# A change to a kernel

A Trainium2 kernel in Tile for eight cores. Each change is traced through the code before it is run; then its result is given, and at the end why.

## The inputs

From the reference program:

~~~python
D_MODEL = 1024
BATCH = 1
SEQ = 2048
DEPTH = 1
HEAD_DIM = 64
FOX_HEADS = 8
SB_HEADS = 4
POOL_GROUPS = 4
POOL_WINDOWS = (2, 4, 8, 16)
POOL_GROUP_DIM = 64
FOX_W = FOX_HEADS * HEAD_DIM
SB_W = SB_HEADS * HEAD_DIM
POOL_W = POOL_GROUPS * POOL_GROUP_DIM
D_MIX = FOX_W + POOL_W + SB_W
Q_BLOCK = 128
EPS = 1e-6
NEG = -1e30
IN_SPLITS = (
    FOX_W, FOX_W, FOX_W, FOX_W,
    FOX_HEADS,
    POOL_W, POOL_W,
    SB_W, SB_W, SB_W, SB_W,
)
D_IN = sum(IN_SPLITS)
kernel_name = "hybrid_fox_pool_stickbreak_parallel_heads"
_drawn_inputs = setup_float32
def setup_float32(seed: int = 0) -> dict:
    key = jax.random.key(0)
    ks = jax.random.split(key, 10)
    x = jax.random.normal(ks[0], (BATCH, SEQ, D_MODEL), jnp.float32)
    norm_g = 1.0 + 0.02 * jax.random.normal(ks[1], (DEPTH, D_MODEL), jnp.float32)
    w_in = jax.random.normal(ks[2], (DEPTH, D_MODEL, D_IN), jnp.float32) * D_MODEL ** -0.5
    b_f = jax.random.uniform(ks[3], (DEPTH, FOX_HEADS), jnp.float32, 1.0, 4.0)
    q_norm_g = 1.0 + 0.02 * jax.random.normal(ks[4], (DEPTH, HEAD_DIM), jnp.float32)
    k_norm_g = 1.0 + 0.02 * jax.random.normal(ks[5], (DEPTH, HEAD_DIM), jnp.float32)
    w_pool = jax.random.normal(ks[6], (DEPTH, POOL_GROUPS, POOL_GROUP_DIM, POOL_GROUP_DIM), jnp.float32) * POOL_GROUP_DIM ** -0.5
    pool_scale = 1.0 + 0.02 * jax.random.normal(ks[7], (DEPTH, POOL_W), jnp.float32)
    w_out = jax.random.normal(ks[8], (DEPTH, D_MIX, D_MODEL), jnp.float32) * D_MIX ** -0.5
    return {"x": x, "norm_g": norm_g, "w_in": w_in, "b_f": b_f, "q_norm_g": q_norm_g,
            "k_norm_g": k_norm_g, "w_pool": w_pool, "pool_scale": pool_scale, "w_out": w_out}
def setup_float32(seed=0):
    import zlib
    import numpy as np
    out = dict(_drawn_inputs(seed))
    spreads = {}
    factors = {'norm_g': 5.034, 'q_norm_g': 8.0, 'k_norm_g': 8.0, 'pool_scale': 8.0}
    for name, (base, spread) in spreads.items():
        noise = np.random.default_rng([zlib.crc32(name.encode()), seed]).standard_normal(out[name].shape)
        drawn = base * np.exp(spread * noise) if base else spread * noise
        out[name] = __import__('jax').numpy.asarray(drawn.astype(out[name].dtype))
    for name, factor in factors.items():
        out[name] = (out[name] * factor).astype(out[name].dtype)
    return out
def setup_inputs():
    return {k: jnp.asarray(v).astype(jnp.bfloat16) for k, v in setup_float32(0).items()}
~~~

## The kernel

This version passes the check below. Lines that stand in the diff are not repeated here, as marked.

~~~python
from contextlib import ExitStack
import numpy as np
import ml_dtypes
import concourse.bass as bass
from concourse import mybir
AF = mybir.ActivationFunctionType
ALU = mybir.AluOpType
AX = mybir.AxisListType
BF = mybir.dt.bfloat16
F32 = mybir.dt.float32
GROUPS = [list(range(8))]
NEG = -30000.0
def input_shard_spec():
    return {
        "b_f": (None, ("core_a", "core_b", "hbm")),
        "w_pool": (None, ("core_a", "core_b"), None, "hbm"),
        "pool_scale": (None, ("core_a", "core_b", "hbm")),
    }
def _bf(a):
    return np.ascontiguousarray(a.astype(ml_dtypes.bfloat16))
def _consts():
    i = np.arange(128)
    ident = np.eye(128)
    neg_kq = np.where(i[:, None] <= i[None, :], 0.0, NEG)
    neg_qk = neg_kq.T
    tri_ex = np.where(i[:, None] > i[None, :], -1.0, 0.0)
    neg_ones = -np.ones((128, 128))
    c_all = np.concatenate([neg_kq, neg_qk, tri_ex, neg_ones], axis=1)
    s_, t_, b_ = (v.reshape(-1) for v in np.meshgrid(np.arange(8), np.arange(2), np.arange(8), indexing="ij"))
    sbm = []
    for r in range(8):
        q = 128 * t_ + 16 * s_ + 2 * b_ + (r % 2)
        sbm.append(np.concatenate([np.where(128 * d + i[:, None] < q[None, :], 0.0, NEG) for d in range(2)]
                                  + [np.full((128, 128), NEG)], axis=1))
    sbm = np.stack(sbm)
    bands = []
    for r in range(8):
        w = 2 ** (r // 2 + 1)
        q = i[None, :]
        j = i[:, None]
        cur = np.where((q - j >= 0) & (q - j < w), 1.0 / w, 0.0) - ident
        prv = np.where((q + 128 - j) < w, 1.0 / w, 0.0)
        cnt = np.minimum(q + 1, w)
        first = np.where((q - j >= 0) & (q - j < w), 1.0 / cnt, 0.0) - ident
        bands.append(np.concatenate([cur, prv, first], axis=1))
    tri_f = np.where(i[:, None] <= i[None, :], 1.0, 0.0)
    ones_f = np.ones((128, 128))
    f = np.concatenate([tri_f, ones_f], axis=1).astype(np.float32)
    return _bf(ident), _bf(c_all), _bf(sbm), _bf(np.stack(bands)), f
# ... lines 50 to 104 stand in the diff
        _kernel(tc, ins, outs)
def _kernel(tc, ins, outs):
    nc = tc.nc
    x, out = ins["x"][0], outs[0][0]
    w_in, w_out = ins["w_in"][0], ins["w_out"][0]
    c_id, c_all, c_sbm, c_band, c_f = _consts()
    d_id = nc.inline_tensor(c_id, name="c_id")
    d_all = nc.inline_tensor(c_all, name="c_all")
    d_sbm = nc.inline_tensor(c_sbm, name="c_sbm")
    d_band = nc.inline_tensor(c_band, name="c_band")
    d_f = nc.inline_tensor(c_f, name="c_f")
    pid = nc.sync.partition_id()
    ppid = nc.gpsimd.partition_id()
# ... lines 118 to 126 stand in the diff
        tc.sbuf_pool(name="work", bufs=2) as wp,
    ):
        eps = cp.tile([128, 1], F32, name="eps")
        nc.vector.memset(eps[:], 1e-6)
        warm = cp.tile([128, 1], F32, name="warm")
        nc.scalar.activation(warm[:], eps[:], AF.Sqrt)
        idt = cp.tile([128, 128], BF, name="idt")
        nc.scalar.dma_start(out=idt[:], in_=d_id[:])
        ident = idt[:]
        g8 = cp.tile([8, 128], BF, name="g8")
        nc.scalar.dma_start(out=g8[:], in_=ins["norm_g"][0].rearrange("(k p) -> k p", p=128))
        xs = wj.tile([128, 2, 1024], BF, name="xs", bufs=1)
        wN = cp.tile([128, 8, 385], BF, name="wN")
        wS = cp.tile([128, 8, 192], BF, name="wS")
        wX = wj.tile([128, 8, 64], BF, name="wX", bufs=1)
        wv = w_in.rearrange("(k p) c -> p k c", p=128)
# ... lines 143 to 153 stand in the diff
        ldw(wN[:, :, 129:193], pid * 64 + 1536, 64)
        ldw(wN[:, :, 193:225], pid * 32 + 2312, 32)
        ldw(wN[:, :, 225:289], hp * 64 + 3080, 64)
        ldw(wN[:, :, 321:385], pid * 64 + 1024, 64)
        wpl = cp.tile([64, 32], BF, name="wpl")
        nc.scalar.dma_start(out=wpl[:], in_=ins["w_pool"][0, 0])
        psc = cp.tile([64, 32], BF, name="psc")
        nc.scalar.dma_start(out=psc[:], in_=ins["pool_scale"][0].partition_broadcast(64))
        bfb = cp.tile([128, 1], BF, name="bfb")
        nc.gpsimd.dma_start(out=bfb[:], in_=ins["b_f"][0].partition_broadcast(128))
        gqk = cp.tile([64, 2], BF, name="gqk")
        nc.gpsimd.dma_start(out=gqk[:, 0:1], in_=ins["q_norm_g"][0].unsqueeze(1))
        nc.gpsimd.dma_start(out=gqk[:, 1:2], in_=ins["k_norm_g"][0].unsqueeze(1))
        cst = cp.tile([128, 512], BF, name="cst")
# ... lines 168 to 173 stand in the diff
        nat = cp.tile([128, 16, 257], BF, name="nat")
        nc.gpsimd.memset(nat[:, :, 256:257], 2.0)
        qT = cp.tile([128, 2048], BF, name="qT")
        kT = cp.tile([128, 2048], BF, name="kT")
        nc.gpsimd.memset(qT[64:96, :], 1.0)
        nc.gpsimd.memset(kT[96:128, :], 1.0)
        skT = cp.tile([128, 4, 256], BF, name="skT")
        sqT = cp.tile([128, 1024], BF, name="sqT")
        gS = cp.tile([128, 8, 64], BF, name="gS")
        spt = [cp.tile([128, 4 * c + 4, 256], BF, name=f"sp{c}") for c in range(4)]
        Rt = [cp.tile([128, 4 * c + 3, 256], BF, name=f"R{c}") for c in range(4)]
        zer = cp.tile([128, 4], F32, name="zer")
        nc.vector.memset(zer[:], 0.0)
        inc_ = cp.tile([128, 16], F32, name="inc_")
        mst = cp.tile([128, 16, 32], BF, name="mst")
        nc.gpsimd.memset(mst[:], 0.0)
        wO = cp.tile([128, 8, 1024], BF, name="wO")
        xr = cp.tile([128, 4, 512], BF, name="xr")
        gT = cp.tile([128, 8], F32, name="gT")
        pg = pmisc.tile([128, 8], BF, name="pg", tag="m")
        nc.tensor.transpose(pg[:], g8[:], ident[0:8, 0:8])
        nc.vector.tensor_copy(gT[:], pg[:])
        wps = sm.tile([64, 32], BF, name="wps")
        hs = cp.tile([128, 4, 8, 64], BF, name="hs")
        hT = [cp.tile([128, 8, 8, 64], BF, name=f"hT{c}") for c in range(4)]
        wXT = wj.tile([64, 8, 128], BF, name="wXT", bufs=1)
        ss = sm.tile([128, 2], F32, name="ss")
        rs = sm.tile([128, 2], F32, name="rs")
        for j in range(2):
# ... lines 203 to 209 stand in the diff
            for q in range(2):
                nc.vector.tensor_scalar_mul(xn[:, 512 * q:512 * q + 512], xs[:, j, 512 * q:512 * q + 512], rs[:, j:j + 1])
                pt = pA.tile([128, 4, 2, 64], BF, name="pt", tag="A")
                for k in range(4):
                    nc.tensor.transpose(pt[:, k].rearrange("p h t -> p (h t)"), xn[:, (4 * q + k) * 128:(4 * q + k + 1) * 128], ident)
                pts.append(pt)
            for h in range(2):
                for q in range(2):
                    nc.vector.tensor_tensor(hs[:, 2 * j + h, 4 * q:4 * q + 4, :], pts[q][:, :, h, :],
                                            gT[:, 4 * q:4 * q + 4].unsqueeze(2).to_broadcast([128, 4, 64]), ALU.mult)
# ... lines 220 to 225 stand in the diff
                    nc.tensor.transpose(ptx[:, k, :], wX[:, k, :], ident)
                nc.vector.tensor_copy(wXT[:], ptx[:])
                nc.vector.tensor_tensor(wps[:], wpl[:], psc[:], ALU.mult)
                pw = pmisc.tile([128, 8, 32], F32, name="pw", tag="m")
                for k in range(8):
                    nc.tensor.matmul(pw[:, k, :], lhsT=wXT[:, k, :], rhs=wps[:], start=True, stop=True)
                nc.vector.tensor_copy(wN[:, :, 289:321], pw[:])
        with tc.collective(replica_groups=GROUPS, shared_outs=[t[:] for t in hT], sems=4) as cc:
            incs = []
            for c in range(4):
                incs.append(cc.remote_dma_broadcast_einops(
                    hT[c][:].rearrange("p r k t -> p r (k t)"), hs[:, c].rearrange("p k t -> p (k t)"),
                    remote_sem=cc.sems[c], repeat="R p f -> S p R f"))
            for c in range(4):
# ... lines 240 to 249 stand in the diff
        nc.gpsimd.tensor_copy(xr[0:1, 0, 0:1], hT[3][0:1, 0, 0, 0:1])
        nc.gpsimd.tensor_copy(xr[64:65, 0, 0:1], hT[3][64:65, 0, 0, 0:1])
        nc.sync.dma_start(out=wO[:], in_=w_out.rearrange("(k p) d -> p k d", p=128))
        xv = x.rearrange("(c t s a) (h d) -> c t s a h d", c=4, t=4, s=8, a=16, h=2)
        for c in range(4):
            for h in range(2):
                nc.sync.dma_start(
                    out=xr[64 * h:64 * h + 64, c, :],
                    in_=xv[c, :, bass.ds(pid, 1), :, h, :].squeeze(1),
                )
        bneg = sm.tile([128, 1], F32, name="bneg")
        nc.vector.tensor_scalar_mul(bneg[:], bfb[:], -1.0)
        gcol = cp.tile([96, 2], F32, name="gcol")
        nc.vector.memset(gcol[:], 1.0)
        nc.vector.tensor_scalar_mul(gcol[0:64, 0:1], gqk[:, 0:1], 0.125)
        nc.vector.tensor_copy(gcol[0:64, 1:2], gqk[:, 1:2])
        par = ppid % 2
        Q = {}
        def proj(c):
            hh = hT[c]
            hP = wj.tile([128, 8, 2, 8, 2, 8], BF, name="hP")
            for t in range(4):
                for r2 in range(2):
                    nc.gpsimd.tensor_copy(hP[:, :, t // 2, 4 * r2:4 * r2 + 4, t % 2, :],
                                          hh[:, 2 * t + r2, :, bass.ds(par, 32, 2)].rearrange("p k (s b) -> p k s b", s=4))
# ... lines 275 to 280 stand in the diff
                for k in range(8):
                    for cg in range(2):
                        nc.tensor.matmul(pp[64 * cg:64 * cg + 64, 0:385], lhsT=hh[:, 2 * t + cg, k, :], rhs=wN[:, k, :],
                                         start=(k == 0), stop=(k == 7), tile_position=(0, 64 * cg))
                    if k == 3:
                        yield ("u", 800, 0, 0)
                junk = sm.tile([128, 64], BF, name="junk")
                nc.scalar.activation(junk[:], pp[:, 0:64], AF.Square, accum_out=qss[:, t, 0:1])
# ... lines 289 to 295 stand in the diff
                for cg in range(2):
# ... lines 297 to 303 stand in the diff
                    nc.tensor.matmul(pq[64 * cg:64 * cg + 64, 0:128], lhsT=wS[:, k, 64:128],
                                     rhs=hP[:, k, cg].rearrange("p s t b -> p (s t b)"),
                                     start=(k == 0), stop=(k == 7), tile_position=(0, 64 * cg))
            for cg in range(2):
# ... lines 308 to 314 stand in the diff
                for k in range(8):
# ... lines 316 to 322 stand in the diff
            lf = sm.tile([128, 4], F32, name="lf")
            nc.scalar.activation(lf[:].unsqueeze(2), qk[:, :, 128:129], AF.Softplus, bias=bneg[:], scale=-1.0)
# ... lines 325 to 353 stand in the diff
                nc.tensor.transpose(ptk[0:64, 4 + t, :], qn[:, t, :], ident)
# ... lines 355 to 361 stand in the diff
            yield ("wait", f"sk{c}")
# ... lines 363 to 368 stand in the diff
                    for cg in range(2):
                        hsl = slice(64 * cg, 64 * cg + 64)
                        nc.tensor.matmul(pz[cg][:, e, :], lhsT=skT[hsl, cc, 128 * e:128 * e + 128], rhs=sqT[hsl, 256 * c:256 * c + 256],
                                         start=(e == 0), stop=True, skip_group_check=True)
                if cc == c:
                    for cg in range(2):
                        for e in range(2):
                            if cg:
                                nc.tensor.matmul(pz[cg][:, e, 0:128], lhsT=ident, rhs=sbm[:, 256:384], start=False, stop=True, skip_group_check=True)
                            nc.tensor.matmul(pz[cg][:, e, 128 * cg:128 * cg + 128], lhsT=ident, rhs=sbm[:, 128 * e:128 * e + 128],
                                             start=False, stop=True, skip_group_check=True)
                for cg in (1, 0):
                    nc.scalar.activation(sp[:, 4 * cc + 2 * cg:4 * cc + 2 * cg + 2, :], pz[cg][:], AF.Softplus)
                for kt in range(min(4 * cc + 2, nk - 2), 4 * cc - 2, -1):
                    if kt < 0:
                        continue
                    if kt == nk - 2:
# ... lines 386 to 421 stand in the diff
            i4 = slice(4 * c, 4 * c + 4)
            g = wp.tile([128, 4, 96], BF, name="g")
            gs = wp.tile([128, 2, 64], BF, name="gs")
            G[c] = (g, gs)
            th = wp.tile([128, 4, 96], BF, name="th")
            thS = wp.tile([128, 2, 64], BF, name="thS")
            nc.scalar.activation(th[:], nat[:, i4, 0:96], AF.Tanh, scale=0.5)
            nc.scalar.activation(thS[:], gS[:, 2 * c:2 * c + 2, :], AF.Tanh, scale=0.5)
            nc.vector.scalar_tensor_tensor(g[:], th[:], 1.0, nat[:, i4, 0:96], ALU.add, ALU.mult)
# ... lines 431 to 436 stand in the diff
                nc.tensor.matmul(ppl[:, t, :], lhsT=band[:, 256:384] if i == 0 else band[:, 0:128], rhs=nat[:, i, 160:192], start=True, stop=(i == 0))
                if i:
# ... lines 439 to 445 stand in the diff
            g = G[c][0]
            pv = pacc.tile([128, 4, 65], F32, name="pv", tag="a")
            pts = []
            def pvs(kt):
                for t in range(max(0, kt - 4 * c), 4):
# ... lines 451 to 456 stand in the diff
                q0 = max(0, kt - 4 * c) * 128
                nc.tensor.matmul(pP[:, q0:512], lhsT=kT[:, kt * 128:kt * 128 + 128], rhs=qT[:, 512 * c + q0:512 * c + 512],
                                 start=True, stop=True)
                if diag:
# ... lines 461 to 471 stand in the diff
            mixA = wp.tile([128, 4, 64], BF, name="mixA")
            rcp = wp.tile([128, 4], F32, name="rcp")
            nc.vector.reciprocal(rcp[:].unsqueeze(2), pv[:, :, 64:65])
            fo = wp.tile([128, 4, 64], F32, name="fo")
            nc.vector.tensor_tensor(fo[:], pv[:, :, 0:64], rcp[:].unsqueeze(2).to_broadcast([128, 4, 64]), ALU.mult)
            nc.vector.tensor_tensor(mixA[:], fo[:], g[:, :, 0:64], ALU.mult)
            yield ("u", 0, 0, 900)
            rA = wp.tile([64, 8, 64], BF, name="rA")
            with tc.collective(replica_groups=GROUPS, shared_outs=[rA[:]], sems=1) as cc:
                (s1,) = cc.sems
                i1 = cc.remote_dma_broadcast_einops(rA[:], mixA[:], remote_sem=s1, rearrange="R (S a) t c -> S (t a) R c")
                cc.wait_inc(s1, i1, acquire=[rA[:]])
            G["A", c] = rA
            yield ("set", f"A{c}")
        def stick(c):
            nk = 4 * c + 4
            gs, mixP = G[c][1:3]
            sp, R = spt[c], Rt[c]
            pa = pacc.tile([128, 2, 64], F32, name="pa", tag="a")
            ats = {}
            first = [True]
            def av(k0):
                for kt in (k0 + 1, k0):
                    for u in range(2):
                        if kt < 4 * c + 2 * u + 2:
                            nc.tensor.matmul(pa[:, u, :], lhsT=ats[k0][:, kt % 2, 128 * u:128 * u + 128], rhs=nat[:, kt, 96:160],
# ... lines 498 to 503 stand in the diff
                for kk in (1, 0):
                    kt = k0 + kk
                    nc.tensor.matmul(pB[:, kk, :], lhsT=tri_ex, rhs=sp[:, kt, :], start=True, stop=(kt == nk - 1))
                    if kt < nk - 1:
                        nc.tensor.matmul(pB[:, kk, :], lhsT=neg_ones, rhs=R[:, kt, :], start=False, stop=True)
                eb = wp.tile([128, 2, 256], BF, name="eb", bufs=3)
                nc.scalar.activation(eb[:], pB[:], AF.Exp)
# ... lines 511 to 517 stand in the diff
            yield ("lat", 1500)
            for k0 in (2, 0):
                av(k0)
            mixB = wp.tile([128, 2, 64], BF, name="mixB")
            nc.vector.scalar_tensor_tensor(mixB[:], pa[:], -0.5, gs[:], ALU.mult, ALU.mult)
            yield ("u", 250, 0, 202)
            rP = wp.tile([64, 8, 32], BF, name="rP")
            rB = wp.tile([32, 8, 64], BF, name="rB")
            with tc.collective(replica_groups=GROUPS, shared_outs=[rP[:], rB[:]], sems=2) as cc:
                s2, s3 = cc.sems
                i3 = cc.remote_dma_broadcast_einops(rP[:], mixP[:], remote_sem=s3, rearrange="R (S a) t c -> S (t a) R c")
                i2 = cc.remote_dma_broadcast_einops(rB[:], mixB[:], remote_sem=s2, rearrange="R (S v) u c -> S (u v) R c")
                cc.wait_inc(s3, i3, acquire=[rP[:]])
                cc.wait_inc(s2, i2, acquire=[rB[:]])
            G["B", c] = (rP, rB)
            yield ("set", f"B{c}")
        def outp(c):
# ... lines 535 to 541 stand in the diff
                nc.tensor.transpose(pX[:, h, :], rP[:, 4 * h:4 * h + 4, :].rearrange("p r c -> p (r c)"), ident[0:64, 0:64])
            for r in range(8):
                h, e = r // 2, r % 2
                nc.tensor.transpose(pX[64 * (h % 2):64 * (h % 2) + 64, 2 + h // 2, 32 * e:32 * e + 32], rB[:, r, :], ident[0:32, 0:32])
# ... lines 546 to 569 stand in the diff
                yield ("u", 526, 0, 0)
            os_ = wp.tile([128, 512], BF, name="os_")
            nc.vector.tensor_tensor(os_[:], po[:], xr[:, c, :], ALU.add)
            yield ("u", 0, 0, 602)
            oa = wp.tile([128, 8, 512], BF, name="oa")
            with tc.collective(replica_groups=GROUPS, shared_outs=[oa[:]], sems=1) as cc:
                (s1,) = cc.sems
                i1 = cc.remote_dma_broadcast_einops(oa[:], os_[:], remote_sem=s1, repeat="R p f -> S p R f")
                cc.wait_inc(s1, i1, acquire=[oa[:]])
            ov = out.rearrange("(c t s a) (h d) -> c h t a s d", c=4, t=4, s=8, a=16, h=2)
            for h in range(2):
                for t in range(4):
                    nc.sync.dma_start(out=ov[c, h, t], in_=oa[64 * h + 16 * t:64 * h + 16 * t + 16, :, :])
        def seq(*parts):
            for p in parts:
                yield from (p() if callable(p) else p)
        def ev(kind, name):
# ... lines 587 to 593 stand in the diff
        od.add(2, seq(late(zpass, 0), late(zpass, 1), late(zpass, 2), lambda: ev("wait", "lf2"), lambda: ev("set", "s1"),
                      lambda: ev("wait", "e1"), late(zpass, 3), lambda: ev("wait", "qk3"), lambda: ev("set", "s2")))
        od.add(3, seq(lambda: ev("wait", "s1"),
                      late(gate, 0), late(gate, 1), lambda: ev("wait", "mx0"), late(fox, 0), late(stick, 0),
                      lambda: ev("wait", "mx1"), late(fox, 1), late(stick, 1), lambda: ev("set", "e1"),
                      lambda: ev("wait", "s2"), late(gate, 2), late(gate, 3),
                      lambda: ev("wait", "mx2"), late(fox, 2), late(stick, 2), late(stick, 3),
                      lambda: ev("wait", "mx3"), late(fox, 3)))
        od.add(5, seq(*[late(maxpass, c) for c in range(4)]))
        od.add(6, seq(*[late(outp, c) for c in range(4)]))
        od.run()
~~~

## The check

Each version is built for the chip and then run in the instruction-level simulator with its race detector on. The run must end, and the outputs must be finite and agree with the reference within bounds. A version can fail by a data race, a semaphore race, a deadlock, NaN or inf, wrong values, a read of memory that it has not written, or a refusal by the build. The simulator fills memory that was never written with NaN and refuses most reads of bytes that still belong to an earlier tile. Tile gives a tile its slot at its first write; tiles of one tag take their slots in the order in which the code first writes them, while other ready work may be reordered; a deadlock over slots is found when the kernel is built. The race detector takes semaphore waits and drains, with what follows from them, as order. Queue order serves between TensorE's matmuls and transposes, except in the row-tile case below; on another engine it does not order a compute instruction's write after an earlier compute instruction's read, whatever the distance. It also counts as data races, when nothing orders them, two engines on one PSUM bank and 32-partition quadrant, reads included; two matmuls from different row tiles of one tiling mode into one bank and quadrant; and two Pool instructions in which different Q7 cores both read or both write the same 16 partitions, the cores being counted from each operand's start partition. A wait on an engine's compute instruction covers its earlier compute instructions. Most reads of SBUF or PSUM bytes last written under another tensor's name are refused, padding included.

## Change 1, to the kernel above

~~~diff
--- before.py
+++ after.py
@@ -50,55 +50,69 @@
 def _rsqrt(nc, pool, out, ss, n, scale, tag):
     I32 = mybir.dt.int32
     a = pool.tile([128, n], F32, name="rq_a", tag=tag + "a")
+    h = pool.tile([128, n], F32, name="rq_h", tag=tag + "h")
     t = pool.tile([128, n], F32, name="rq_t", tag=tag + "t")
-    nc.vector.tensor_scalar(a[:], ss, scale, 1e-6, op0=ALU.mult, op1=ALU.add)
-    nc.vector.tensor_scalar(t[:].bitcast(I32), a[:].bitcast(I32), 1, None, op0=ALU.logical_shift_right)
-    nc.vector.tensor_scalar(out.bitcast(I32), t[:].bitcast(I32), -1.0, 1597463007.0, op0=ALU.mult, op1=ALU.add)
+    nc.gpsimd.tensor_scalar(a[:], ss, scale, 1e-6, op0=ALU.mult, op1=ALU.add)
+    nc.gpsimd.tensor_scalar(t[:].bitcast(I32), a[:].bitcast(I32), 1, None, op0=ALU.logical_shift_right)
+    nc.gpsimd.tensor_scalar(out.bitcast(I32), t[:].bitcast(I32), -1.0, 1597463007.0, op0=ALU.mult, op1=ALU.add)
+    nc.gpsimd.tensor_scalar(h[:], a[:], -0.5, None, op0=ALU.mult)
     for _ in range(3):
-        nc.vector.tensor_tensor(t[:], out, out, ALU.mult)
-        nc.vector.scalar_tensor_tensor(t[:], t[:], -0.5, a[:], ALU.mult, ALU.mult)
-        nc.vector.scalar_tensor_tensor(out, t[:], 1.5, out, ALU.add, ALU.mult)
+        nc.gpsimd.tensor_tensor(t[:], out, out, ALU.mult)
+        nc.gpsimd.tensor_tensor(t[:], t[:], h[:], ALU.mult)
+        nc.gpsimd.tensor_scalar(t[:], t[:], 1.5, None, op0=ALU.add)
+        nc.gpsimd.tensor_tensor(out, t[:], out, ALU.mult)
 class _Order:
-    def __init__(self):
+    def __init__(self, pools):
         self.streams, self.ev = [], {}
+        self.pools = {k: [0.0] * n for k, n in pools.items()}
         self.pe = self.act = self.dve = 0.0
     def add(self, prio, gen):
-        self.streams.append([prio, gen, 0.0, None])
-        self.streams.sort(key=lambda s: s[0])
+        self.streams.append(dict(prio=prio, gen=gen, ready=0.0, wait=None, need=None))
+        self.streams.sort(key=lambda s: s["prio"])
+    def start(self, s):
+        return max(s["ready"], self.pools[s["need"]][0] if s["need"] else 0.0)
     def run(self):
         while self.streams:
             live = []
             for s in self.streams:
-                if s[3] is not None and s[3] in self.ev:
-                    s[2], s[3] = max(s[2], self.ev[s[3]]), None
-                if s[3] is None:
+                if s["wait"] in self.ev:
+                    s["ready"], s["wait"] = max(s["ready"], self.ev[s["wait"]]), None
+                if s["wait"] is None:
                     live.append(s)
-            assert live, [s[3] for s in self.streams]
-            ready = [s for s in live if s[2] <= self.pe]
+            assert live, [s["wait"] for s in self.streams]
+            ready = [s for s in live if self.start(s) <= self.pe]
             if not ready:
-                self.pe = min(s[2] for s in live)
+                self.pe = min(self.start(s) for s in live)
                 continue
             s = ready[0]
             try:
-                y = next(s[1])
+                y = next(s["gen"])
             except StopIteration:
                 self.streams.remove(s)
                 continue
             if y[0] == "u":
-                _, pe, act, dve = y
+                pe, act, dve = y[1:4]
+                rel = y[4] if len(y) > 4 else None
                 self.pe += pe
+                end = self.pe
                 if act:
-                    self.act = max(self.act, self.pe) + act
-                    s[2] = max(s[2], self.act - 900)
+                    self.act = end = max(self.act, self.pe + 100) + act
                 if dve:
-                    self.dve = max(self.dve, self.pe) + dve
-                    s[2] = max(s[2], self.dve - 900)
+                    self.dve = end = max(self.dve, (end if rel == "ad" else self.pe) + 100) + dve
+                if s["need"] and rel:
+                    p = self.pools[s["need"]]
+                    p.pop(0)
+                    p.append((self.act if rel == "act" else self.dve if rel == "dve" else max(self.act, self.dve)) + 100)
+                elif not pe:
+                    s["ready"] = max(s["ready"], end)
             elif y[0] == "lat":
-                s[2] = max(self.pe, s[2]) + y[1]
+                s["ready"] = max(self.pe, s["ready"]) + y[1]
+            elif y[0] == "need":
+                s["need"] = y[1]
             elif y[0] == "wait":
-                s[3] = y[1]
+                s["wait"] = y[1]
             elif y[0] == "set":
-                self.ev[y[1]] = max(self.pe, s[2])
+                self.ev[y[1]] = max(self.pe, s["ready"])
 def kernel(tc, ins, outs):
     E = mybir.EngineType
     with tc.manual_schedule(engines={E.Activation, E.PE, E.DVE}):
@@ -118,9 +132,9 @@
     with (
         tc.sbuf_pool(name="const", bufs=1) as cp,
         tc.psum_pool(name="psA", bufs=3) as pA,
-        tc.psum_pool(name="psS", bufs=2) as pS_,
+        tc.psum_pool(name="psP", bufs=2) as pS_,
+        tc.psum_pool(name="psM", bufs=1) as pM_,
         tc.psum_pool(name="acc", bufs=1) as pacc,
-        tc.psum_pool(name="pout", bufs=1) as pout,
         tc.psum_pool(name="misc", bufs=1) as pmisc,
         tc.sbuf_pool(name="small", bufs=2) as sm,
         tc.sbuf_pool(name="projw", bufs=2) as wj,
@@ -143,11 +157,9 @@
         hp = pid // 2
         def ldw(dst, start, n):
             nc.sync.dma_start(out=dst, in_=wv[:, :, bass.ds(start, n)])
-        for j in range(2):
-            for h in range(2):
-                nc.sync.dma_start(out=xs[64 * h:64 * h + 64, j, :], in_=x[bass.ds(pid * 64 + 512 * (2 * j + h), 64), :])
-            if j == 0:
-                ldw(wX[:], hp * 64 + 2056, 64)
+        nc.gpsimd.dma_start(out=xs[64:128, 0, :], in_=x[bass.ds(ppid * 64 + 512, 64), :])
+        nc.sync.dma_start(out=xs[0:64, 0, :], in_=x[bass.ds(pid * 64, 64), :])
+        ldw(wX[:], hp * 64 + 2056, 64)
         ldw(wN[:, :, 0:64], pid * 64, 64)
         ldw(wN[:, :, 64:128], pid * 64 + 512, 64)
         ldw(wN[:, :, 128:129], pid + 2048, 1)
@@ -168,6 +180,8 @@
         neg_kq, neg_qk = cst[:, 0:128], cst[:, 128:256]
         tri_ex, neg_ones = cst[:, 256:384], cst[:, 384:512]
         cf = cp.tile([128, 256], F32, name="cf")
+        nc.scalar.dma_start(out=cf[:], in_=d_f[:])
+        nc.scalar.dma_start(out=cst[:], in_=d_all[:])
         tri_f, ones_f = cf[:, 0:128], cf[:, 128:256]
         sbm = cp.tile([128, 384], BF, name="sbm")
         band = cp.tile([128, 384], BF, name="band")
@@ -203,7 +217,6 @@
             sq = wj.tile([128, 1024], BF, name="sqj", tag="xn")
             nc.scalar.activation(sq[:], xs[:, j, :], AF.Square, accum_out=ss[:, j:j + 1])
             nc.scalar.activation(rs[:, j:j + 1], ss[:, j:j + 1], AF.Sqrt, bias=eps[:], scale=1.0 / 1024)
-        for j in range(2):
             nc.vector.reciprocal(rs[:, j:j + 1], rs[:, j:j + 1])
             xn = wj.tile([128, 1024], BF, name="xn", tag="xn")
             pts = []
@@ -220,6 +233,10 @@
                 if j == 0 and h == 0:
                     nc.vector.tensor_copy(wS[0:1, 0, :].rearrange("p (a b) -> p a b", a=3)[:, :, 0:1],
                                           hs[0:1, 0, 0, 0:3].unsqueeze(2))
+                    nc.gpsimd.tensor_copy(xs[0:1, 1, 0:1], hs[0:1, 0, 0, 0:1])
+                    nc.gpsimd.tensor_copy(xs[64:65, 1, 0:1], hs[64:65, 0, 0, 0:1])
+                    for e in range(2):
+                        nc.sync.dma_start(out=xs[64 * e:64 * e + 64, 1, :], in_=x[bass.ds(pid * 64 + 512 * (2 + e), 64), :])
             if j == 0:
                 ptx = pmisc.tile([64, 8, 128], BF, name="ptx", tag="m")
                 for k in range(8):
@@ -240,10 +257,8 @@
                 cc.wait_inc(cc.sems[c], incs[c], acquire=[hT[c][:]])
         for gi, off in enumerate((2824, 2568, 3336)):
             ldw(wS[:, :, gi * 64:(gi + 1) * 64], hp * 64 + off, 64)
-        for dst in (cf[0:1, 0:1], cst[0:1, 0:1], sbm[0:1, 0:1], band[0:1, 0:1]):
+        for dst in (sbm[0:1, 0:1], band[0:1, 0:1]):
             nc.gpsimd.tensor_copy(dst, hs[0:1, 1, 0, 0:1])
-        nc.sync.dma_start(out=cf[:], in_=d_f[:])
-        nc.sync.dma_start(out=cst[:], in_=d_all[:])
         nc.sync.dma_start(out=sbm[:], in_=d_sbm[bass.ds(pid, 1), :, :].squeeze(0))
         nc.sync.dma_start(out=band[:], in_=d_band[bass.ds(pid, 1), :, :].squeeze(0))
         nc.gpsimd.tensor_copy(wO[0:1, 0, 0:1], hT[3][0:1, 0, 0, 0:1])
@@ -275,6 +290,7 @@
             qk = sm.tile([128, 4, 129], F32, name="qk")
             qss = sm.tile([128, 4, 2], F32, name="qss")
             Q[c] = (qk, qss)
+            yield ("need", "P")
             for t in range(4):
                 i = 4 * c + t
                 pp = pS_.tile([128, 512], F32, name="pp", tag="s")
@@ -289,7 +305,7 @@
                 nc.scalar.activation(junk[:], pp[:, 64:128], AF.Square, accum_out=qss[:, t, 1:2])
                 nc.scalar.copy(qk[:, t, :], pp[:, 0:129])
                 nc.vector.tensor_copy(nat[:, i, 0:256], pp[:, 129:385])
-                yield ("u", 800, 600, 331)
+                yield ("u", 800, 600, 331, "ad")
             yield ("set", f"pp{c}")
             pk = pS_.tile([128, 512], F32, name="pk", tag="s")
             for k in range(8):
@@ -297,7 +313,7 @@
                     nc.tensor.matmul(pk[64 * cg:64 * cg + 64, 0:256], lhsT=wS[:, k, 0:64], rhs=hh[:, 4 * cg:4 * cg + 4, k, :],
                                      start=(k == 0), stop=(k == 7), tile_position=(0, 64 * cg))
             nc.scalar.copy(skT[:, c, :], pk[:, 0:256])
-            yield ("u", 1050, 264, 0)
+            yield ("u", 1050, 264, 0, "act")
             pq = pS_.tile([128, 512], F32, name="pq", tag="s")
             for k in range(8):
                 for cg in range(2):
@@ -308,7 +324,7 @@
                 dsts = [sqT[64 * e:64 * e + 64, 256 * c + 128 * cg:256 * c + 128 * cg + 128] for e in range(2)]
                 nc.scalar.mul(dsts[0], pq[64 * cg:64 * cg + 64, 0:128], 0.125)
                 nc.vector.tensor_scalar_mul(dsts[1], pq[64 * cg:64 * cg + 64, 0:128], 0.125)
-            yield ("u", 550, 320, 400)
+            yield ("u", 550, 320, 400, "both")
             yield ("set", f"sk{c}")
             pgs = pS_.tile([128, 2, 64], F32, name="pgs", tag="s")
             for n in range(2):
@@ -316,7 +332,7 @@
                     nc.tensor.matmul(pgs[:, n, :], lhsT=hP[:, k, n].rearrange("p s t b -> p (s t b)"), rhs=wS[:, k, 128:192],
                                      start=(k == 0), stop=(k == 7))
             nc.vector.tensor_copy(gS[:, 2 * c:2 * c + 2, :], pgs[:])
-            yield ("u", 650, 0, 198)
+            yield ("u", 650, 0, 198, "dve")
         def prep(c):
             yield ("wait", f"pp{c}")
             qk, qss = Q[c]
@@ -325,29 +341,29 @@
             yield ("u", 0, 100, 0)
             qrs = sm.tile([128, 4, 2], F32, name="qrs")
             _rsqrt(nc, sm, qrs[:].rearrange("p a b -> p (a b)"), qss[:].rearrange("p a b -> p (a b)"), 8, 1.0 / 64, "q")
-            yield ("u", 0, 0, 1600)
             qn = sm.tile([128, 4, 64], BF, name="qn")
             kn = sm.tile([128, 4, 96], BF, name="kn")
             nc.gpsimd.memset(kn[:, :, 64:96], 0.0)
-            nc.vector.tensor_tensor(kn[:, :, 0:64], qk[:, :, 64:128], qrs[:, :, 1:2].to_broadcast([128, 4, 64]), ALU.mult)
-            nc.vector.tensor_tensor(qn[:], qk[:, :, 0:64], qrs[:, :, 0:1].to_broadcast([128, 4, 64]), ALU.mult)
-            yield ("u", 0, 0, 660)
-            pc = pmisc.tile([128, 8], F32, name="pc", tag="m")
-            nc.tensor.matmul(pc[:, 0:4], lhsT=tri_f, rhs=lf[:], start=True, stop=True)
-            nc.tensor.matmul(pc[:, 4:8], lhsT=ones_f, rhs=lf[:], start=True, stop=True)
-            tot = sm.tile([128, 4], F32, name="tot")
-            nc.vector.tensor_copy(tot[:], pc[:, 4:8])
-            nc.vector.tensor_tensor_scan(inc_[:, 4 * c:4 * c + 4], tot[:], zer[:, 0:4],
+            nc.gpsimd.tensor_tensor(kn[:, :, 0:64], qk[:, :, 64:128], qrs[:, :, 1:2].to_broadcast([128, 4, 64]), ALU.mult)
+            nc.gpsimd.tensor_tensor(qn[:], qk[:, :, 0:64], qrs[:, :, 0:1].to_broadcast([128, 4, 64]), ALU.mult)
+            lx = sm.tile([128, 4], F32, name="lx")
+            nc.vector.tensor_tensor_scan(inc_[:, 4 * c:4 * c + 4], lf[:], zer[:, 0:4],
                                          inc_[:, 4 * c - 1:4 * c] if c else 0.0, ALU.add, ALU.add)
+            nc.vector.tensor_sub(lx[:], inc_[:, 4 * c:4 * c + 4], lf[:])
+            yield ("u", 0, 0, 250)
+            yield ("lat", 300)
+            yield ("need", "m")
+            pc = pmisc.tile([128, 4], F32, name="pc", tag="m")
+            nc.tensor.matmul(pc[:], lhsT=tri_f, rhs=lf[:], start=True, stop=False)
+            nc.tensor.matmul(pc[:], lhsT=ones_f, rhs=lx[:], start=False, stop=True)
             nl = sm.tile([128, 4], F32, name="nl")
-            nc.vector.tensor_sub(nl[:], inc_[:, 4 * c:4 * c + 4], tot[:])
-            nc.vector.tensor_tensor(nl[:], pc[:, 0:4], nl[:], ALU.add)
+            nc.vector.tensor_copy(nl[:], pc[:])
             for s in range(3):
-                nc.vector.tensor_copy(kn[:, :, 64 + s:65 + s], nl[:].unsqueeze(2))
+                nc.gpsimd.tensor_copy(kn[:, :, 64 + s:65 + s], nl[:].unsqueeze(2))
                 if s < 2:
-                    nc.vector.tensor_tensor(nl[:].unsqueeze(2), nl[:].unsqueeze(2), kn[:, :, 64 + s:65 + s], ALU.subtract)
-            yield ("u", 150, 0, 1000)
-            yield ("lat", 1200)
+                    nc.gpsimd.tensor_tensor(nl[:].unsqueeze(2), nl[:].unsqueeze(2), kn[:, :, 64 + s:65 + s], ALU.subtract)
+            yield ("u", 100, 0, 70, "dve")
+            yield ("lat", 3500)
             ptk = pmisc.tile([96, 8, 128], BF, name="ptk", tag="m")
             for t in range(4):
                 nc.tensor.transpose(ptk[:, t, :], kn[:, t, :], ident)
@@ -355,7 +371,7 @@
             cs = slice(512 * c, 512 * c + 512)
             nc.vector.tensor_scalar_mul(kT[0:96, cs], ptk[:, 0:4].rearrange("p k t -> p (k t)"), gcol[:, 1:2])
             nc.vector.tensor_scalar_mul(qT[0:64, cs], ptk[0:64, 4:8].rearrange("p k t -> p (k t)"), gcol[0:64, 0:1])
-            yield ("u", 700, 0, 800)
+            yield ("u", 700, 0, 800, "dve")
             yield ("lat", 900)
             yield ("set", f"qk{c}")
         def zpass(c):
@@ -363,6 +379,7 @@
             yield ("lat", 500)
             sp, R = spt[c], Rt[c]
             nk = 4 * c + 4
+            yield ("need", "A")
             for cc in range(c, -1, -1):
                 pz = [pA.tile([128, 2, 256], F32, name="pz", tag="A") for _ in range(2)]
                 for e in range(2):
@@ -386,36 +403,39 @@
                         nc.gpsimd.tensor_copy(R[:, kt, :], sp[:, kt + 1, :])
                     else:
                         nc.gpsimd.tensor_tensor(R[:, kt, :], R[:, kt + 1, :], sp[:, kt + 1, :], ALU.add)
-                yield ("u", 262 + (400 if cc == c else 0), 956, 0)
+                yield ("u", 262 + (400 if cc == c else 0), 478, 0, "act")
+                yield ("u", 0, 478, 0, "act")
             yield ("set", f"z{c}")
         def maxpass(c):
             yield ("wait", f"qk{c}")
             mx = sm.tile([128, 4, 4], F32, name="mx")
             m1 = sm.tile([128, 4], F32, name="m1")
+            yield ("need", "M")
             for t in range(4):
                 i = 4 * c + t
                 n = 128 * (i + 1)
                 for s0 in range(0, n, 512):
                     w = min(512, n - s0)
                     last = s0 + w == n
-                    ps = pS_.tile([128, 512], F32, name="ps", tag="s")
+                    ps = pM_.tile([128, 512], F32, name="ps", tag="x")
                     nc.tensor.matmul(ps[:, 0:w], lhsT=qT[0:96, i * 128:i * 128 + 128], rhs=kT[0:96, s0:s0 + w], start=True, stop=True)
                     if last:
                         nc.tensor.matmul(ps[:, w - 128:w], lhsT=ident, rhs=neg_qk, start=False, stop=True, skip_group_check=True)
                     nc.vector.reduce_max(mx[:, t, s0 // 512:s0 // 512 + 1], ps[:, 0:w], axis=AX.X)
-                    yield ("u", w * 0.515 + 66 * last, 0, w * 1.04 + 65)
+                    yield ("u", w * 0.515 + 66 * last, 0, w * 1.04 + 65, "dve")
             nc.vector.tensor_reduce(m1[:], mx[:, :, 0:c + 1], axis=AX.X, op=ALU.max, negate=True)
             ms = mst[:, 4 * c:4 * c + 4, :]
             nc.vector.tensor_copy(ms[:, :, 0:1], m1[:].unsqueeze(2))
             nc.vector.tensor_tensor(ms[:, :, 1:2], m1[:].unsqueeze(2), ms[:, :, 0:1], ALU.subtract)
             yield ("u", 0, 0, 250)
-            yield ("lat", 1200)
+            yield ("lat", 300)
+            yield ("need", "m")
             pm = pmisc.tile([32, 4, 128], BF, name="pm", tag="m")
             for t in range(4):
                 nc.tensor.transpose(pm[:, t, :], ms[:, t, :], ident)
             nc.vector.tensor_copy(qT[96:128, 512 * c:512 * c + 512], pm[:].rearrange("p t q -> p (t q)"))
-            yield ("u", 280, 0, 331)
-            yield ("lat", 1200)
+            yield ("u", 280, 0, 331, "dve")
+            yield ("lat", 700)
             yield ("set", f"mx{c}")
         G = {}
         def gate(c):
@@ -431,6 +451,7 @@
             nc.vector.scalar_tensor_tensor(gs[:], thS[:], 1.0, gS[:, 2 * c:2 * c + 2, :], ALU.add, ALU.mult)
             yield ("u", 0, 600, 700)
             mixP = wp.tile([128, 4, 32], BF, name="mixP")
+            yield ("need", "m")
             ppl = pmisc.tile([128, 4, 32], F32, name="ppl", tag="m")
             for t in range(4):
                 i = 4 * c + t
@@ -439,7 +460,7 @@
                     nc.tensor.matmul(ppl[:, t, :], lhsT=band[:, 128:256], rhs=nat[:, i - 1, 160:192], start=False, stop=True)
             nc.vector.scalar_tensor_tensor(mixP[:], ppl[:], 0.5, g[:, :, 64:96], ALU.mult, ALU.mult)
             G[c] = (g, gs, mixP)
-            yield ("u", 150, 0, 202)
+            yield ("u", 150, 0, 202, "dve")
         LAG = 3
         def fox(c):
             nk = 4 * c + 4
@@ -451,6 +472,7 @@
                     nc.tensor.matmul(pv[:, t, :], lhsT=pts[kt][:, t * 128:t * 128 + 128], rhs=nat[:, kt, 192:257],
                                      start=(kt == 0 and t == 0), stop=True, skip_group_check=True)
             for kt in range(nk):
+                yield ("need", "A")
                 pP = pA.tile([128, 512], F32, name="pP", tag="A")
                 pT = wp.tile([128, 512], BF, name="pT", bufs=LAG + 3)
                 diag = kt >= 4 * c
@@ -461,11 +483,12 @@
                     nc.tensor.matmul(pP[:, q0:q0 + 128], lhsT=ident, rhs=neg_kq, start=False, stop=True, skip_group_check=True)
                 nc.scalar.activation(pT[:, q0:512], pP[:, q0:512], AF.Exp)
                 pts.append(pT)
-                yield ("u", (512 - q0) * 0.515 + 66 * diag, (512 - q0) * 0.84 + 50, 0)
+                yield ("u", (512 - q0) * 0.515 + 66 * diag, (512 - q0) * 0.84 + 50, 0, "act")
+                yield ("need", None)
                 if kt >= LAG:
                     pvs(kt - LAG)
                     yield ("u", 132, 0, 0)
-            yield ("lat", 900)
+            yield ("lat", 700)
             for kt in range(max(0, nk - LAG), nk):
                 pvs(kt)
             yield ("u", 250, 0, 0)
@@ -498,6 +521,7 @@
                                              start=first[0], stop=True, skip_group_check=True)
                             first[0] = False
             for k0 in range(nk - 2, -1, -2):
+                yield ("need", "A")
                 e1 = wp.tile([128, 2, 256], F32, name="e1", bufs=2)
                 nc.scalar.activation(e1[:], sp[:, k0:k0 + 2, :], AF.Exp, scale=-1.0)
                 pB = pA.tile([128, 2, 256], F32, name="pB", tag="A")
@@ -511,7 +535,8 @@
                 at = wp.tile([128, 2, 256], BF, name="at", bufs=5)
                 nc.vector.scalar_tensor_tensor(at[:], e1[:], 1.0, eb[:], ALU.subtract, ALU.mult)
                 ats[k0] = at
-                yield ("u", 524, 956, 602)
+                yield ("u", 524, 956, 602, "ad")
+                yield ("need", None)
                 if k0 + 4 in ats:
                     av(k0 + 4)
                     yield ("u", 132, 0, 0)
@@ -535,7 +560,8 @@
             yield ("wait", f"B{c}")
             yield ("lat", 5500)
             rP, rB = G["B", c]
-            po = pout.tile([128, 512], F32, name="po", tag="o")
+            yield ("need", "m")
+            po = pS_.tile([128, 512], F32, name="po", tag="s")
             pX = pmisc.tile([128, 4, 64], BF, name="pX", tag="m")
             mT = wp.tile([128, 8, 64], BF, name="mT")
             for h in range(2):
@@ -546,24 +572,27 @@
             nc.vector.tensor_copy(mT[:, 4:6, :], pX[:, 0:2, :])
             for h in range(2):
                 nc.vector.tensor_copy(mT[:, 6 + h, :].rearrange("p (v e) -> p e v", e=2), pX[:, 2 + h, :].rearrange("p (e v) -> p e v", e=2))
-            yield ("u", 400, 0, 450)
+            yield ("u", 400, 0, 450, "dve")
             yield ("lat", 700)
             def mm(ks):
                 for k in ks:
                     for cg in range(2):
                         nc.tensor.matmul(po[64 * cg:64 * cg + 64, :], lhsT=mT[:, k, :], rhs=wO[:, k, 512 * cg:512 * cg + 512],
                                          start=(k == 4), stop=(k == 3), tile_position=(0, 64 * cg), skip_group_check=True)
+            yield ("need", None)
             for ks in ((4, 5), (6, 7)):
                 mm(ks)
                 yield ("u", 526, 0, 0)
             yield ("wait", f"A{c}")
             yield ("lat", 5500)
             rA = G["A", c]
+            yield ("need", "m")
             pX = pmisc.tile([128, 4, 64], BF, name="pX2", tag="m")
             for h in range(4):
                 nc.tensor.transpose(pX[:, h, :], rA[:, 2 * h:2 * h + 2, :].rearrange("p r c -> p (r c)"), ident[0:64, 0:64])
             nc.vector.tensor_copy(mT[:, 0:4, :], pX[:])
-            yield ("u", 200, 0, 330)
+            yield ("u", 200, 0, 330, "dve")
+            yield ("need", None)
             yield ("lat", 500)
             for ks in ((0, 1), (2, 3)):
                 mm(ks)
@@ -587,7 +616,7 @@
             yield (kind, name)
         def late(f, c):
             return lambda: f(c)
-        od = _Order()
+        od = _Order(dict(A=3, P=2, M=1, m=1))
         od.add(9, seq(*[late(proj, c) for c in range(4)]))
         od.add(1, seq(late(prep, 0), late(prep, 1), late(prep, 2), lambda: ev("set", "lf2"),
                       lambda: ev("wait", "e1"), late(prep, 3)))
~~~

### Trace

1. The diff, in order.
   - `_rsqrt`: seven-plus ops move from Vector to GpSimd; new tile `h` `[128, n]` fp32.
   - `_Order`: dict streams, modelled pools A=3, P=2, M=1, m=1; changes emission order only.
   - Pools: `psS`(2) and `pout`(1) become `psP`(2) and `psM`(1).
   - Loads: `xs[64:128,0]` on GpSimd, `xs[0:64,0]` on sync; `xs[:,1]` later, behind two one-element copies.
   - `cf` and `cst` load early on scalar; their gate copies go.
   - The two setup `j` loops merge.
   - `proj`, `zpass`, `fox`, `stick`: yields only.
   - `prep`: scan on `lf`, new `lx`, `pc` is `[128,4]`, several ops on GpSimd.
   - `maxpass`: `ps` goes to `pM_` tag "x".
   - `outp`: `po` goes to `pS_` tag "s".

2. `_rsqrt` numbers. Before: `t = y*y`, then `t*(-0.5)*a`, then `(t+1.5)*y`. After: `h = -0.5*a`, `t = y*y`, `t = t*h`, `t+1.5`, `out = t*out`. These are the same Newton step, three times. The seed is still shift by 1, then times -1 plus 1597463007 into the int32 view. Does GpSimd take it? `ss` is `qss`, an SBUF tile filled by `accum_out`; `a`, `h`, `t` and `qrs` are SBUF tiles. The Trainium skill's GPSIMD page says ordinary elementwise work computes in fp32, so seed rounding is as small as on Vector. `h` is written before its first read. It grows the pool by 2 × 32 bytes. The skill does not list GpSimd's legal shift ops; nothing printed refuses one.

3. Pool hazards. Could consecutive GpSimd ops race between Q7 cores? All the `_rsqrt` and `prep` operands start at partition 0 and span 128, so core k serves 16k..16k+15 in each, for reads and writes alike. The in-place `t[:], t[:], h[:]` chain carries Tile dependencies. The copies `xs[64:65, 1, 0:1]` from `hs[64:65, 0, 0, 0:1]` start at 64, so the core counted is 0. No other GpSimd compute op in the printed lines touches those bytes of `xs` or `hs`; the broadcast reads all of `hs`. The Q7-core rule asks that different Q7 cores both read or both write the same 16 partitions, not the same bytes, so this is likely closed, not surely.

4. `xs` loads. At j=0, `Square` reads `xs[:,0,:]`, both halves of which are loaded: partitions 64..127 from row `ppid*64+512`, 0..63 from `pid*64`. The old loop gave h=1, j=0 the row `pid*64+512`, equal. For j=1 the old rows were `pid*64+512*(2+h)`; the new are `512*(2+e)`, equal. The DMA is coded inside j=0 after `hs` for h=0, thus before j=1's `Square`. The gate copies read `hs` at k=0, written just above by the Vector multiply. A DMA then overwrites the gate elements in each half, with a tracked write-after-write. No byte of `xs[:,1]` is read unwritten.

5. Merged loop and tag "xn" with two slots. The order of first writes was sq0, sq1, xn0, xn1; now it is sq0, xn0, sq1, xn1. sq0 has no reader, so sq1 takes its slot; xn1 takes the slot of whichever is free, xn0 needing only its transposes, issued earlier on PE. `rs[:, j]` is written by Sqrt before `reciprocal` of the same j. No cycle.

6. `cf` and `cst`. Both DMAs stand after the tile calls, and the removed copies were the only other writers shown. `tri_f`, `ones_f`, `tri_ex` and `neg_*` are read later. `sbm` and `band` keep gate and load. Closed.

7. `prep` arithmetic. Old: `nl = tri@lf + inclusive(total) - total`. New: `inc_` is a per-partition inclusive scan of `lf`, started at `inc_[:, 4c-1]`; `lx = inc_ - lf` is exclusive; `ones@lx` sums it over partitions. For c=0, t=0: `lx`=0, `pc = tri@lf`. For t=2: `lx = lf0+lf1`, giving the total of two tiles. For c=3 the start is column 11, the sum of twelve tiles. It agrees with the old formula. The matmuls are start then stop in one bank, same columns, so they accumulate by the PSUM page's flags. `nl` is copied out of PSUM by Vector, and only then read by GpSimd, which cannot access PSUM. `kn` and `qn` come from `qk`, copied to SBUF by scalar. `kn[:, :, 64:67]` is written after the memset. All legal.

8. PSUM space: 3 + 2 + 1 + 1 + 1 = 8 banks, as before. `pc` shrinks; `ps` is 2 KiB.

9. Slots. Tag "x" has one: each `ps` is written, reduced and released within its unit. Tag "m" has one: `pc`, `ptk`, `pm`, `ppl`, `pX`, `pX2` each have their matmuls and reader between two yields, so no stream splits them.
   Tag "s": could `po`, held from k=4 to the A half, starve `pp`? Only one `po` lives at a time, leaving one slot that `pp` frees by scalar and Vector reads. Further, `outp(0)` waits for B0, behind "s1", which follows the whole of `prep` 2, hence pp2 and several µs of modelled latency. `proj(3)` needs about 8.6 µs from pp2's successors, so it is largely or wholly emitted before. `po` waits at most for the reads of a projection tile emitted before it. A0 is set in `fox(0)` before `stick(0)` sets B0, so nothing `po` needs stands behind it.

10. `qk` with two slots under fixed ACT order. Does `proj(2)` write `qk` before `prep(0)` reads it? `prep(0)` has priority 1 and issues its Softplus after pp0; `prep(0)` models about 7 µs, `proj` about 8.6 µs per chunk, so `prep(1)` also begins near pp1. `proj(3)` needs `qk(1)`, read by then. The GpSimd readers are free to be scheduled. `prep(3)` waits on e1 but no fifth chunk reuses its slot.

11. `_Order` mechanics. `need` names are all keys; `pop(0)` then append keeps each list's length. Units without `rel` skip the pool. The `wait` names all have setters, and `need` delays only time, since `self.pe` jumps to the earliest `start`. The assert is not reached by it.

12. Weighing. No fault is certain. The riskiest new access is `po` sharing tag "s" with `pp`; it closes on one live `po` and the order of B0 after `prep` 2. The remaining doubt is GpSimd's shift and integer-view ops, and slot order. The forecast is a pass.

Verdict before the run: it passes the check (chance of passing: 73 in 100).

### Result

The version was refused by the build.

~~~text
AssertionError: tensor_scalar on nc.gpsimd: op0=logical_shift_right and op1=bypass must each be one of bypass, add, subtract, mult, max, min, is_equal, is_gt, is_ge, is_le, is_lt, the Pool engine's TENSOR_SCALAR op set (neuron-cc: NCC_IXCG966 "Instruction engine check failed (Pool)"; a bit-vector op pair is a Vector-engine-only form there, NCC_IBIR766). not_equal and the bit-vector ops run on nc.vector.tensor_scalar; divide, pow, mod and abs_max on neither engine's tensor_scalar
~~~

## Trying a fix

The message refuses a `tensor_scalar` on `nc.gpsimd` whose pair is `op0=logical_shift_right`, `op1=bypass`: the Pool set it lists has no bit-vector op. The change set this off in `_rsqrt`, where the line from `a[:].bitcast(I32)` to `t[:].bitcast(I32)`, shift 1, went from `nc.vector` to `nc.gpsimd`; the absent second op is the bypass. Steps 2 and 12 left this as a doubt. The other `tensor_scalar` lines moved in `_rsqrt` use only mult and add, both listed, and no other printed `tensor_scalar` on `nc.gpsimd` shifts. A repair has to supply the halved bit pattern from an engine that has the shift. The message names `nc.vector`, so that one line goes back; the seed arithmetic and all three Newton rounds stay on GpSimd.

~~~diff
--- before.py
+++ after.py
@@ -54,5 +54,5 @@
     t = pool.tile([128, n], F32, name="rq_t", tag=tag + "t")
     nc.gpsimd.tensor_scalar(a[:], ss, scale, 1e-6, op0=ALU.mult, op1=ALU.add)
-    nc.gpsimd.tensor_scalar(t[:].bitcast(I32), a[:].bitcast(I32), 1, None, op0=ALU.logical_shift_right)
+    nc.vector.tensor_scalar(t[:].bitcast(I32), a[:].bitcast(I32), 1, None, op0=ALU.logical_shift_right)
     nc.gpsimd.tensor_scalar(out.bitcast(I32), t[:].bitcast(I32), -1.0, 1597463007.0, op0=ALU.mult, op1=ALU.add)
     nc.gpsimd.tensor_scalar(h[:], a[:], -0.5, None, op0=ALU.mult)
~~~

The only shift on Pool is gone, and the same Vector line passed in the kernel before the change. Vector now waits for Pool's `a`, and Pool waits for `t`; both follow code order and depend on nothing emitted later, so no cycle is expected. Tiles and space are unchanged. The remaining risks are the int32 multiply-add on Pool and a slot deadlock around `qk` or `po` that the refusal hid. These leave a pass more likely than not. Chance of passing: 73 in 100.

The patched version passed the check.

The run confirms that the build takes the shift on Vector and the rest of `_rsqrt` on GpSimd, and that the whole version passes; it was not run on a chip. The patch cures the fault for the check. It gives up one of the 16 calls that the change has on GpSimd in `_rsqrt`, and Vector now waits there for Pool's `a`. The try says that a repair has to supply the halved bit pattern from an engine that has the shift. That is too strict: the halving could also be folded into the seed as a multiplication by -0.5, with no shift at all. That form was not tested.

## Why change 1 failed

The op set of a `tensor_scalar` belongs to the engine that runs it, so a call that is legal on one engine may be refused on another with the same operands. The message is the source of the rule. Before the change every call of `_rsqrt` stood on `nc.vector`, which takes bit-vector ops. The build stopped before any question of order or values.

On a chip. The build refuses this version, so no program exists and nothing reaches a chip.

The trace in hindsight. Step 2 reached the deciding line and left it. It asked "Does GpSimd take it?", checked that the operands are in SBUF, and ended with "nothing printed refuses one". The absence of a refusal was taken as permission. Step 12 kept "GpSimd's shift and integer-view ops" as a doubt, yet it ranked the sharing of tag "s" by `po` as the riskiest access and forecast a pass.

The code gave a warning: `logical_shift_right` is the one bit operation among the calls moved in `_rsqrt`, and everything else there is arithmetic. The Trainium skill's page on Vector scalar operands and raw-bit mode describes logical shifts under a bit-vector mode of that engine, while the fp32 elementwise arithmetic that step 2 took from the GPSIMD page is no support for a shift. That does not prove the refusal, but it marks the move as unsupported.

In `_rsqrt` the 12 Vector calls, 3 plus 3 rounds of 3, become 16 GpSimd calls, 4 plus 3 rounds of 4. The times in steps 9 and 10 were estimates; the patched version keeps that scheduling code and passed.

To carry over. When a change moves a `tensor_scalar` from `nc.vector` to `nc.gpsimd`, check each `op0` and `op1` against the Pool set in the message; a shift or other bit-vector op has to stay on Vector even when its operands are in SBUF.
